# A change to a kernel

A Trainium2 kernel in Tile for eight cores. Each change is traced through the code before it is run; then its result is given, and at the end why.

## The reference

~~~python
import math
import jax, jax.numpy as jnp
from jax import lax
import numpy as np
D_MODEL = 1024
BATCH = 1
SEQ = 2048
DEPTH = 1
MIX_WIDTH = D_MODEL
CONV_WIDTH = MIX_WIDTH // 2
SSM_WIDTH = MIX_WIDTH - CONV_WIDTH
CONV_KERNEL = 31
SSM_GROUP = 16
SSM_GROUPS = SSM_WIDTH // SSM_GROUP
SSM_STATE = 64
IN_COLS = 2 * CONV_WIDTH + SSM_WIDTH
FFN_HIDDEN = ((8 * D_MODEL + 3 * 256 - 1) // (3 * 256)) * 256
DT_MIN = 1e-3
DT_MAX = 1e-1
NORM_EPS = 1e-6
kernel_name = "hybrid_conformer_s5_parallel_encoder"
def rms_norm(x, g):
    xf = x.astype(jnp.float32)
    y = xf * lax.rsqrt(jnp.mean(xf * xf, axis=-1, keepdims=True) + NORM_EPS)
    return (y * g.astype(jnp.float32)).astype(x.dtype)
def layer_norm(x, g, b):
    xf = x.astype(jnp.float32)
    mu = jnp.mean(xf, axis=-1, keepdims=True)
    var = jnp.mean(jnp.square(xf - mu), axis=-1, keepdims=True)
    y = (xf - mu) * lax.rsqrt(var + NORM_EPS)
    return (y * g.astype(jnp.float32) + b.astype(jnp.float32)).astype(x.dtype)
def depthwise_conv(h, w, b):
    c = h.shape[-1]
    y = lax.conv_general_dilated(
        h, w[:, None, :].astype(h.dtype), window_strides=(1,),
        padding=[(CONV_KERNEL // 2, CONV_KERNEL // 2)],
        dimension_numbers=("NWC", "WIO", "NWC"), feature_group_count=c)
    return y + b.astype(h.dtype)
def _linear_combine(e1, e2):
    a1, b1 = e1
    a2, b2 = e2
    return a2 * a1, a2 * b1 + b2
def s5_direction(u_c, a_re, a_im, log_dt, b_re, b_im, c_re, c_im, reverse):
    f32 = jnp.float32
    lam = lax.complex(a_re.astype(f32), a_im.astype(f32))
    dt = jnp.exp(log_dt.astype(f32))[:, None]
    a_bar = jnp.exp(lam * dt)
    b_bar = ((a_bar - 1.0) / lam)[:, :, None] * lax.complex(b_re.astype(f32), b_im.astype(f32))
    bu = jnp.einsum("blgh,gph->blgp", u_c, b_bar)
    a_seq = jnp.broadcast_to(a_bar, (1, u_c.shape[1]) + a_bar.shape)
    _, states = lax.associative_scan(_linear_combine, (a_seq, bu), reverse=reverse, axis=1)
    c_mat = lax.complex(c_re.astype(f32), c_im.astype(f32))
    return jnp.real(jnp.einsum("blgp,ghp->blgh", states, c_mat))
def s5_mixer(u, a_re, a_im, log_dt, b_re, b_im, c_re, c_im, d_skip, glu_w, glu_b):
    bsz, length, _ = u.shape
    uf = u.astype(jnp.float32).reshape(bsz, length, SSM_GROUPS, SSM_GROUP)
    u_c = uf.astype(jnp.complex64)
    y_fwd = s5_direction(u_c, a_re[0], a_im[0], log_dt[0], b_re[0], b_im[0], c_re[0], c_im[0], False)
    y_bwd = s5_direction(u_c, a_re[1], a_im[1], log_dt[1], b_re[1], b_im[1], c_re[1], c_im[1], True)
    y = (y_fwd + y_bwd).reshape(bsz, length, SSM_WIDTH) + d_skip.astype(jnp.float32) * uf.reshape(bsz, length, SSM_WIDTH)
    z = jax.nn.gelu(y)
    z = z * jax.nn.sigmoid(z @ glu_w.astype(jnp.float32) + glu_b.astype(jnp.float32))
    return z.astype(u.dtype)
def setup_float32(seed: int = 0) -> dict:
    key = jax.random.key(0)
    ks = jax.random.split(key, 24)
    f32 = jnp.float32
    L2 = (DEPTH, 2)
    def nrm(k, shape, scale):
        return jax.random.normal(k, shape, f32) * scale
    def gain(k, shape):
        return 1.0 + 0.05 * jax.random.normal(k, shape, f32)
    n_idx = jnp.arange(SSM_STATE, dtype=f32)
    a_im_base = jnp.broadcast_to(math.pi * n_idx, L2 + (SSM_GROUPS, SSM_STATE))
    return {
        "x": jax.random.normal(ks[0], (BATCH, SEQ, D_MODEL), f32),
        "mix_norm_pre": gain(ks[1], (DEPTH, D_MODEL)),
        "mix_norm_post": gain(ks[2], (DEPTH, D_MODEL)),
        "w_in": nrm(ks[3], (DEPTH, D_MODEL, IN_COLS), D_MODEL ** -0.5),
        "conv_dw_w": nrm(ks[4], (DEPTH, CONV_KERNEL, CONV_WIDTH), CONV_KERNEL ** -0.5),
        "conv_dw_b": nrm(ks[5], (DEPTH, CONV_WIDTH), 0.02),
        "conv_ln_g": gain(ks[6], (DEPTH, CONV_WIDTH)),
        "conv_ln_b": nrm(ks[7], (DEPTH, CONV_WIDTH), 0.02),
        "ssm_a_re": -0.5 + 0.01 * jax.random.normal(ks[8], L2 + (SSM_GROUPS, SSM_STATE), f32),
        "ssm_a_im": a_im_base + 0.01 * jax.random.normal(ks[9], L2 + (SSM_GROUPS, SSM_STATE), f32),
        "ssm_log_dt": jax.random.uniform(ks[10], L2 + (SSM_GROUPS,), f32, math.log(DT_MIN), math.log(DT_MAX)),
        "ssm_b_re": nrm(ks[11], L2 + (SSM_GROUPS, SSM_STATE, SSM_GROUP), (2 * SSM_GROUP) ** -0.5),
        "ssm_b_im": nrm(ks[12], L2 + (SSM_GROUPS, SSM_STATE, SSM_GROUP), (2 * SSM_GROUP) ** -0.5),
        "ssm_c_re": nrm(ks[13], L2 + (SSM_GROUPS, SSM_GROUP, SSM_STATE), (2 * SSM_STATE) ** -0.5),
        "ssm_c_im": nrm(ks[14], L2 + (SSM_GROUPS, SSM_GROUP, SSM_STATE), (2 * SSM_STATE) ** -0.5),
        "ssm_d": nrm(ks[15], (DEPTH, SSM_WIDTH), 1.0),
        "ssm_glu_w": nrm(ks[16], (DEPTH, SSM_WIDTH, SSM_WIDTH), SSM_WIDTH ** -0.5),
        "ssm_glu_b": nrm(ks[17], (DEPTH, SSM_WIDTH), 0.02),
        "w_out": nrm(ks[18], (DEPTH, MIX_WIDTH, D_MODEL), MIX_WIDTH ** -0.5),
        "ffn_norm_pre": gain(ks[19], (DEPTH, D_MODEL)),
        "ffn_norm_post": gain(ks[20], (DEPTH, D_MODEL)),
        "ffn_w_gate": nrm(ks[21], (DEPTH, D_MODEL, FFN_HIDDEN), D_MODEL ** -0.5),
        "ffn_w_up": nrm(ks[22], (DEPTH, D_MODEL, FFN_HIDDEN), D_MODEL ** -0.5),
        "ffn_w_down": nrm(ks[23], (DEPTH, FFN_HIDDEN, D_MODEL), FFN_HIDDEN ** -0.5),
    }
def reference_float32(x, mix_norm_pre, mix_norm_post, w_in, conv_dw_w, conv_dw_b, conv_ln_g, conv_ln_b,
              ssm_a_re, ssm_a_im, ssm_log_dt, ssm_b_re, ssm_b_im, ssm_c_re, ssm_c_im, ssm_d,
              ssm_glu_w, ssm_glu_b, w_out, ffn_norm_pre, ffn_norm_post, ffn_w_gate, ffn_w_up,
              ffn_w_down):
    for layer in range(DEPTH):
        h = rms_norm(x, mix_norm_pre[layer])
        proj = h @ w_in[layer]
        conv_val = proj[..., :CONV_WIDTH]
        conv_gate = proj[..., CONV_WIDTH:2 * CONV_WIDTH]
        u = proj[..., 2 * CONV_WIDTH:]
        c = conv_val * jax.nn.sigmoid(conv_gate)
        c = depthwise_conv(c, conv_dw_w[layer], conv_dw_b[layer])
        c = jax.nn.silu(layer_norm(c, conv_ln_g[layer], conv_ln_b[layer]))
        s = s5_mixer(u, ssm_a_re[layer], ssm_a_im[layer], ssm_log_dt[layer], ssm_b_re[layer],
                     ssm_b_im[layer], ssm_c_re[layer], ssm_c_im[layer], ssm_d[layer],
                     ssm_glu_w[layer], ssm_glu_b[layer])
        mixed = jnp.concatenate([c, s.astype(c.dtype)], axis=-1) @ w_out[layer]
        x = x + rms_norm(mixed, mix_norm_post[layer])
        h = rms_norm(x, ffn_norm_pre[layer])
        f = (jax.nn.silu(h @ ffn_w_gate[layer]) * (h @ ffn_w_up[layer])) @ ffn_w_down[layer]
        x = x + rms_norm(f, ffn_norm_post[layer])
    return x
_drawn_inputs = setup_float32
def setup_float32(seed=0):
    import zlib
    import numpy as np
    out = dict(_drawn_inputs(seed))
    spreads = {}
    factors = {'conv_ln_b': 4.017,
     'ssm_a_re': 200.0,
     'ssm_glu_b': 8.0,
     'ssm_a_im': 34.608,
     'ssm_log_dt': 37.296,
     'ssm_b_re': 48.248,
     'ssm_b_im': 48.28,
     'ssm_c_re': 47.488,
     'ssm_c_im': 48.432}
    for name, (base, spread) in spreads.items():
        noise = np.random.default_rng([zlib.crc32(name.encode()), seed]).standard_normal(out[name].shape)
        drawn = base * np.exp(spread * noise) if base else spread * noise
        out[name] = __import__('jax').numpy.asarray(drawn.astype(out[name].dtype))
    for name, factor in factors.items():
        out[name] = (out[name] * factor).astype(out[name].dtype)
    return out
def setup_inputs():
    return {k: jnp.asarray(v).astype(jnp.bfloat16) for k, v in setup_float32(0).items()}
def reference(**inputs):
    out = reference_float32(**{k: v.astype(jnp.float32) for k, v in inputs.items()})
    return jax.tree.map(lambda v: v.astype(jnp.bfloat16), out)
~~~

## The kernel

This version passes the check below. Parts that the changes do not touch are left out, as marked.

~~~python
import contextlib
import numpy as np
import ml_dtypes
import concourse.bass as bass
import concourse.tile as tile
from concourse import mybir
from concourse.libnrt import PhysicalAddress, get_dma_mask_from_physical, logical_to_physical_core_id
F32 = mybir.dt.float32
BF16 = mybir.dt.bfloat16
ALU = mybir.AluOpType
ACTF = mybir.ActivationFunctionType
NB = 2
T = 8 * NB
NC = 2048 // T
NK = T + 1 + NC
EPS = 1e-6
TWO_PI = 2.0 * np.pi
SIN_SCALE = 6.283185
MAGIC = 1.5 * 2.0 ** 23
def input_shard_spec():
    return {}
def kernel(tc, ins, outs):
    nc = tc.nc
    out = outs[0]
    PE, DVE, ACT, POOL = nc.tensor, nc.vector, nc.scalar, nc.gpsimd
# ... lines 26 to 31 left out
    kk_np = np.tile(np.concatenate([np.arange(T + 1), T * np.arange(NC)]).astype(np.float32)[None], (128, 1))
    consts_np = np.concatenate([ident_np, mask8_np, shift_np, kk_np], axis=1).astype(ml_dtypes.bfloat16)
    NCON = consts_np.shape[1]
    consts_d = nc.inline_tensor(consts_np, name="consts_d")
    sync_dep = mybir.DependencyInfo(mybir.DependencyClass.Sync, mybir.DependencyReason.SCHED_ONLY)
    def after(load, inst):
        tc.add_manual_dep(load.ins, inst.ins.name, sync_dep, reason="keeps the DMA engines free for a send")
    with tc.sbuf_pool(name="sb", bufs=1) as sb, \
# ... lines 40 to 44 left out
        def bank(dt=F32, cols=512):
            return psp.tile([128, cols], dt, name="ps", tag="ps")
        def slow(eng, out_, in_):
            return eng.dma_start(out=out_, in_=in_, allow_slow_non_contiguous=True)
        def chan_vec(name, n, behind=None):
            t_ = sb.tile([128, n], BF16, name="v_" + name)
            ld = slow(nc.sync, t_[:], ins[name][0].rearrange("(k p) -> p k", p=128))
            if behind is not None:
                after(ld, behind)
            return t_
        def chan_load(name, pat, behind):
            t_ = sb.tile([128, 4], BF16, name="v_" + name)
            after(slow(nc.sync, t_[:], ins[name][0].rearrange(pat, c=4)), behind)
            return t_
        QO, QN = 16, 48
        QW = QN + 15
        T0 = ea.tile([8, QW, 8], BF16, name="T0")
# ... lines 62 to 66 left out
        consts = sb.tile([128, NCON], BF16, name="consts")
# ... lines 68 to 73 left out
        X = sb.tile([128, 2, 1024], BF16, name="X")
# ... lines 75 to 79 left out
        def win_load(sec, parts=2):
            win[sec] = ea.tile([128, 8, 512], BF16, name=f"win{sec}")
            for h in range(parts):
                win_half(sec, h)
        def win_half(sec, h):
            ks = slice(4 * h, 4 * h + 4)
            return nc.sync.dma_start(out=win[sec][:, ks], in_=winv[:, ks, sec:sec + 512])
        win_u = [ea.tile([128, 4, 512], BF16, name=f"win_u{i}") for i in range(2)]
        def win_u_load(i):
            nc.sync.dma_start(out=win_u[i][:], in_=winv[:, 4 * i:4 * i + 4, 1024:1536])
        a_raw = sb.tile([128, 2, 4], BF16, name="a_raw")
        ldt = sb.tile([128, 4], BF16, name="ldt")
        Bt = ea.tile([128, 2, 4, 16], BF16, name="Bt")
        Crow = ea.tile([128, 2, 64], BF16, name="Crow")
# ... lines 94 to 104 left out
        half_pi = sb.tile([128, 1], F32, name="half_pi")
        POOL.memset(half_pi[:], float(np.pi / 2))
        mhalf = sb.tile([128, 2], F32, name="mhalf")
        POOL.memset(mhalf[:], -0.5)
        mask8f = sb.tile([128, 8], F32, name="mask8f")
        POOL.tensor_copy(out=mask8f[:], in_=mask8)
        ones = sb.tile([128, 128], BF16, name="ones")
# ... lines 112 to 123 left out
        dc0 = sb.tile([16, 4], BF16, name="dc0")
# ... lines 125 to 128 left out
        Tq = ea.tile([128, QN, 8], BF16, name="Tq")
        cbias = sb.tile([128, 4], BF16, name="cbias")
# ... lines 131 to 137 left out
        junk = sb.tile([128, 1024], BF16, name="junk")
        def rstd_of(ss, parts, eps, name):
            r = wk.tile([128, 1], F32, name="rs_" + name)
            m = wk.tile([128, 1], F32, name="rm_" + name)
            if parts == 2:
                DVE.scalar_tensor_tensor(out=m[:], in0=ss[:, 0:1], scalar=eps, in1=ss[:, 1:2],
                                         op0=ALU.add, op1=ALU.add)
            else:
                DVE.tensor_scalar(out=m[:], in0=ss[:, 0:1], scalar1=eps, scalar2=None, op0=ALU.add)
            POOL.tensor_tensor(out=r[:], in0=m[:], in1=mhalf[:, 0:1], op=ALU.pow)
            return r
        def square_sum(src, ss, i, j=0):
            ACT.activation(out=junk[:, j:j + src.shape[-1]], in_=src, func=ACTF.Square, scale=1.0 / 32,
                           accum_out=ss[:, i:i + 1])
        def diagonal(r):
            d = wk.tile([128, 128], BF16, name="dgx")
            DVE.tensor_scalar(out=d[:], in0=ident, scalar1=r[:, 0:1], scalar2=None, op0=ALU.mult)
            return d
        def transposed(xs, d):
            pt = (bank(), bank())
            for k in range(8):
                PE.matmul(pt[k // 4][:, k % 4 * 128:(k % 4 + 1) * 128], lhsT=xs[:, k * 128:(k + 1) * 128], rhs=d[:],
                          start=True, stop=True)
            return pt
        def evacuate_v(pt, dst, t, g):
            DVE.tensor_tensor(out=dst[:, 0:4, t * 128:(t + 1) * 128],
                              in0=pt[0][:, 0:512].rearrange("p (k n) -> p k n", k=4),
                              in1=g[:, 0:4].unsqueeze(2).to_broadcast([128, 4, 128]), op=ALU.mult)
        def evacuate_a(pt, dst, t, gf):
            for k in range(4, 8):
                ACT.activation(out=dst[:, k, t * 128:(t + 1) * 128], in_=pt[1][:, (k - 4) * 128:(k - 3) * 128],
                               func=ACTF.Copy, scale=gf[:, k:k + 1])
        def evacuate(pt, dst, t, g, gf):
            evacuate_v(pt, dst, t, g)
            evacuate_a(pt, dst, t, gf)
        def warm(n):
            wb = bank()
            for _ in range(n):
                PE.matmul(wb[:], lhsT=ident, rhs=consts[:, 0:512], start=True, stop=True)
        warm(7)
        gpre_f = sb.tile([128, 8], F32, name="gpre_f")
        hT = ea.tile([128, 8, 256], BF16, name="hT")
        sqs = [sb.tile([128, 2], F32, name=f"sqx{t}") for t in range(2)]
        npar = [0]
        def par(n=4, nm=None):
            npar[0] += 1
            return sb.tile([128, n], F32, name=nm or f"par{npar[0]}")
        def tt(o, a, b, op, eng=DVE):
            eng.tensor_tensor(out=o, in0=a, in1=b, op=op)
        def ts(o, a, s1, s2, o0, o1=None, eng=DVE):
            if o1 is None:
                eng.tensor_scalar(out=o, in0=a, scalar1=s1, scalar2=None, op0=o0)
            else:
                eng.tensor_scalar(out=o, in0=a, scalar1=s1, scalar2=s2, op0=o0, op1=o1)
        are, aim = a_raw[:, 0, :], a_raw[:, 1, :]
        xr, th, trn, rnd, fr, afr, sh, ch, lm, tmp, den = (par() for _ in range(11))
        mag = ea.tile([128, 4, T + 1], F32, name="mag")
        ang = ea.tile([128, 4, NK], F32, name="ang")
        angr = ea.tile([128, 4, NK], F32, name="angr")
        absa = ea.tile([128, 4, NK], F32, name="absa")
        Sn = ea.tile([128, 4, T + 1], F32, name="Sn")
        Cs = ea.tile([128, 4, T + 1], F32, name="Cs")
        Cb = ea.tile([128, 4, NC], BF16, name="Cb")
        S2 = ea.tile([128, 4, 2, NC], BF16, name="S2")
# ... lines 202 to 205 left out
        dt_ = sb.tile([128, 4], F32, name="dt_")
        rst = []
        junk_v = sb.tile([128, 512], BF16, name="junk_v")
# ... lines 209 to 221 left out
        ACT.preload_act_table_set("silu_and_others")
        ts(trn[:], trn[:], float(1.0 / TWO_PI), None, ALU.mult)
        dgs.append(diagonal(rst[1]))
        ts(rnd[:], trn[:], MAGIC, -MAGIC, ALU.add, ALU.add)
# ... lines 226 to 240 left out
        uT = ea.tile([128, 4, 256], BF16, name="uT")
        cT = ea.tile([128, 4, 256], BF16, name="cT")
        U = ea.tile([128, 4, 256], BF16, name="U")
        Cc = ea.tile([128, 4, 256], BF16, name="Cc")
        ZS = ea.tile([128, 4, 256], BF16, name="ZS")
        CS = ea.tile([128, 4, 256], BF16, name="CS")
        Zr = ea.tile([128, 4, 256], BF16, name="Zr")
        Cr = ea.tile([128, 4, 256], BF16, name="Cr")
        A2A = "R (S h) c n -> S (R h) c n"
        def win_cols(k, sec, ct):
            if sec == 1024:
                return win_u[k // 4][:, k % 4, ct * 128:(ct + 1) * 128]
            return win[sec][:, k, :].rearrange("p (a q c) -> p a c q", a=4, c=2)[:, ct // 2, ct % 2]
        with tc.collective(replica_groups=groups, shared_outs=[U[:], Cc[:], Zr[:], Cr[:]], sems=6) as cc:
            s_u, s_c, s_c3, s_d, s_z, s_k = cc.sems
            def exchange_halves(dst, src, sem, cts=slice(0, 4)):
                inc = 0
                for b in range(2):
                    r_ = slice(b * 64, b * 64 + 64)
                    inc += cc.remote_dma_broadcast_einops(dst[r_, cts], src[r_, cts], remote_sem=sem, rearrange=A2A, sizes={"h": 8})
                cc.wait_inc(sem, inc, acquire=[dst[:, cts]])
                return cc.last_trigger
            def exchange(dst, src, sem, cts=slice(0, 4)):
                inc = cc.remote_dma_broadcast_einops(dst[:, cts], src[:, cts], remote_sem=sem, rearrange=A2A, sizes={"h": 16})
                cc.wait_inc(sem, inc, acquire=[dst[:, cts]])
                return cc.last_trigger
            XS = ea.tile([128, 4, 2, NC + 2], BF16, name="XS")
            POOL.memset(XS[:, :, :, 0:1], 0.0)
            POOL.memset(XS[:, :, :, NC + 1:NC + 2], 0.0)
            CM = ea.tile([128, 8, 3, 16, 8], BF16, name="CM")
            def conv_matrix(e):
                w_ = Tq[:, :, e].rearrange("p (d t) -> p d t", t=16)[:, :, ::-1]
                POOL.tensor_tensor(out=CM[:, e], in0=w_.unsqueeze(3).to_broadcast([128, 3, 16, 8]),
                                   in1=mask8.unsqueeze(1).unsqueeze(1).to_broadcast([128, 3, 16, 8]), op=ALU.mult)
# ... lines 275 to 282 left out
            Pr = ea.tile([128, 4, T + 1], F32, name="Pr")
            Pi = ea.tile([128, 4, T + 1], F32, name="Pi")
            E1, q1, q2, w1, w2 = par(), par(), par(), par(8), par(8)
            cq2 = sb.tile([128, 2, 4], F32, name="cq2")
# ... lines 287 to 306 left out
            PrE = ea.tile([128, 4, T + 1, 16], BF16, name="PrE")
            PiE = ea.tile([128, 4, T + 1, 16], BF16, name="PiE")
            bq = ea.tile([128, 4, 2, 2, 16], BF16, name="bq")
            bt = [ea.tile([128, 2, 4, 16], F32, name=f"bt{i}") for i in range(2)]
# ... lines 311 to 316 left out
            def spread(d, P_, E_, copy):
                copy(out=E_[:, 2 * d:2 * d + 2], in_=P_[:, 2 * d:2 * d + 2].unsqueeze(3).to_broadcast([128, 2, T + 1, 16]))
            S5 = [128, 2, 2, T, 16]
            def product(o_, d, x, E_, q, w_, sel, eng=DVE):
                tt(o_[:, x], E_[:, 2 * d + x, sel].unsqueeze(1).to_broadcast([128, 2, T, 16]),
                   q[:, 2 * d + x, w_].unsqueeze(2).to_broadcast([128, 2, T, 16]), ALU.mult, eng)
# ... lines 323 to 326 left out
            tB1 = ea.tile(S5, BF16, name="tB1")
            product(tB1, 1, 0, PiE, bq, 1, slice(0, T), POOL)
            up_ = [bank() for _ in range(4)]
            def u_part(ct, ks, ts_=slice(0, 256)):
                for k in ks:
                    PE.matmul(up_[ct][:, ts_], lhsT=win_cols(k, 1024, ct), rhs=hT[:, k, ts_],
                              start=(k == 0 and ts_.start == 0), stop=(k == 7), skip_group_check=True)
# ... lines 334 to 345 left out
            gluw = ea.tile([128, 4, 512], BF16, name="gluw")
            wout = ea.tile([128, 8, 1024], BF16, name="wout")
            gpost = sb.tile([128, 1024], BF16, name="gpost")
            def wout_conv(a, behind):
                ld = nc.sync.dma_start(out=wout[a * 64:a * 64 + 64, 0:4, :].rearrange("q (b c) j -> q b c j", b=2),
                                       in_=ins["w_out"][0, 0:512].rearrange("(a b q c) j -> a q b c j", a=2, b=2, c=2)[a])
                after(ld, behind)
# ... lines 353 to 359 left out
            def conv_vec(name):
                t_ = sb.tile([128, 4], BF16, name="v_" + name)
                for a in range(2):
                    after(slow(nc.sync, t_[a * 64:a * 64 + 64].rearrange("q (b c) -> q b c", b=2),
                               ins[name][0].rearrange("(a b q c) -> a q b c", a=2, b=2, c=2)[a]), t_u)
                return t_
            cln_g, cln_b = conv_vec("conv_ln_g"), conv_vec("conv_ln_b")
            glu_b = chan_load("ssm_glu_b", "(c q) -> q c", t_u)
# ... lines 368 to 370 left out
            HC = (5, 5, 6, 6)
            wgc, wuc = [None] * 4, [None] * 4
            def ffn_tiles(i, pool):
                c0, c1 = sum(HC[:i]) * 128, sum(HC[:i + 1]) * 128
                wgc[i] = pool.tile([128, 8, c1 - c0], BF16, name=f"wg{i}", tag=f"wg{i}")
                wuc[i] = pool.tile([128, 8, c1 - c0], BF16, name=f"wu{i}", tag=f"wu{i}")
            def ffn_load(i, which, ks=slice(0, 8), behind=None):
                c0, c1 = sum(HC[:i]) * 128, sum(HC[:i + 1]) * 128
                w_, v_ = (wgc, wgv) if which == 0 else (wuc, wuv)
                ld = nc.sync.dma_start(out=w_[i][:, ks], in_=v_[:, ks, c0:c1])
                if behind is not None:
                    after(ld, behind)
            GT, OT = ([ea.tile([128, 2, 2, T, 16], BF16, name=f"{nm}{d}") for d in range(2)] for nm in ("GT", "OT"))
            def table(dst, d, q, sel, op, eng=DVE, tB=None):
                tA = wk.tile(S5, BF16, name="tA")
                made = tB is not None
                tB = tB if made else wk.tile(S5, BF16, name="tB")
                for x in range(2):
                    product(tA, d, x, PrE, q, 0, sel, eng)
                if not made:
                    for x in range(2):
                        product(tB, d, x, PiE, q, 1, sel, eng)
                tt(dst[d][:], tA[:], tB[:], op, eng)
            rev = slice(T - 1, None, -1)
            rr = ea.tile([128, 2, 2, 2, NC], F32, name="rr")
            G = [ea.tile([128, 2, NB, 128], BF16, name=f"G{x}") for x in range(4)]
            def g_part(x):
                p = bank(BF16, 2 * NB * 128)
                for ri in range(2):
                    for i in range(NB):
                        o = (ri * NB + i) * 128
                        PE.transpose(p[:, o:o + 128], GT[x // 2][:, x % 2, ri, 8 * i:8 * i + 8, :].rearrange("p k h -> p (k h)"), ident)
                ACT.copy(out=G[x][:].rearrange("p a b c -> p (a b c)"), in_=p[:])
# ... lines 404 to 407 left out
            def gate(ct, j, sec, ks=range(8)):
                for k in ks:
                    for a in range(2):
                        o = j * 256 + a * 128
                        for b in range(2):
                            PE.matmul(gp[ct][b * 64:b * 64 + 64, o:o + 128], lhsT=win_cols(k, sec, 4 * a + ct),
                                      rhs=hT[:, k, b::2], start=(k == 0 and a == 0), stop=(k == 7), tile_position=(0, b * 64),
                                      skip_group_check=True)
            tgs = [None] * 4
            def gate_tanh(ct):
                tg = ea.tile([128, 256], F32, name=f"tg{ct}")
                ACT.activation(out=tg[:], in_=gp[ct][:, 0:256], func=ACTF.Tanh, scale=0.5)
                tgs[ct] = tg
# ... lines 421 to 432 left out
            cq = ea.tile([128, 4, 2, 2, 16], BF16, name="cq")
# ... lines 434 to 437 left out
            def spread_decay(cp):
                POOL.tensor_copy(out=rr[:, cp].rearrange("p d r m -> p d (r m)"),
                                 in_=mag[:, cp::2, T:T + 1].to_broadcast([128, 2, 2 * NC]))
            spread_decay(0)
            ts(cq[:, :, 0, 1], cq[:, :, 1, 0], -1.0, None, ALU.mult, eng=POOL)
            POOL.tensor_copy(out=cq[:, :, 1, 1], in_=cq[:, :, 0, 0])
            Dd = ea.tile([16, 4, 16], BF16, name="Dd")
# ... lines 445 to 456 left out
            Vs = ea.tile([128, 2, 2, 2, NC], BF16, name="Vs")
# ... lines 458 to 471 left out
            for cp in range(2):
                for d in range(2):
                    vv = vbs[cp][:, 2 * d * NC:(2 * d + 2) * NC].rearrange("p (r m) -> p r m", r=2)
                    ACT.copy(out=Vs[:, cp, d], in_=vv if d == 0 else vv[:, :, ::-1])
            Vm = ea.tile([128, 2, 2, 2, NC], BF16, name="Vm")
            Vt = ea.tile([128, 2, 2, 2, NC], BF16, name="Vt")
            zz = ea.tile([128, 2, 2, 2, NC], BF16, name="zz")
# ... lines 479 to 482 left out
            def demodulate(cp):
                tt(Vm[:, cp], Vs[:, cp], coef[cp][0], ALU.mult)
                tt(Vt[:, cp], Vs[:, cp, :, ::-1, :], coef[cp][1], ALU.mult)
                tt(Vm[:, cp], Vm[:, cp], Vt[:, cp], ALU.add)
            def scan(cp):
                DVE.tensor_tensor_scan(out=fl(zz[:, cp]), data0=fl(rr[:, cp]), data1=fl(Vm[:, cp]), initial=0.0,
                                       op0=ALU.mult, op1=ALU.add)
            def modulate(cp):
                tt(Vm[:, cp], zz[:, cp], coef[cp][0], ALU.mult)
                tt(Vt[:, cp], zz[:, cp, :, ::-1, :], coef[cp][1], ALU.mult)
                tt(XS[:, cp, :, 1:NC + 1], Vm[:, cp, 0], Vt[:, cp, 0], ALU.subtract)
                tt(XS[:, 2 + cp, :, NC:0:-1], Vm[:, cp, 1], Vt[:, cp, 1], ALU.subtract)
            def value(ct):
                gate(ct, 1, 0)
            def gated(ct):
                DVE.scalar_tensor_tensor(out=cT[:, ct, :], in0=tgs[ct][:], scalar=1.0, in1=gp[ct][:, 256:512],
                                         op0=ALU.add, op1=ALU.mult)
            w = (NB - 1) * 128
            def m_part(cp):
                mp = [bank(), bank()]
                for d in range(2):
                    x = 2 * d + cp
                    gblk = slice(T - 8, T) if d == 0 else slice(0, 8)
                    oblk = slice(0, T - 8) if d == 0 else slice(8, T)
                    for ri in range(2):
                        for c2 in range(2):
# ... lines 509 to 518 left out
            for d in range(2):
                for ct in range(4):
                    x, c2 = 2 * d + ct // 2, ct % 2
                    pr = slice(c2 * 64, c2 * 64 + 64)
                    blk = slice(T - 8, T) if d == 0 else slice(0, 8)
                    o = x * 16
                    for ri in range(2):
# ... lines 526 to 529 left out
            KL = ea.tile([128, 2, 64], BF16, name="KL")
# ... lines 531 to 538 left out
            def conv_matrices(hs):
                for h in hs:
                    w_ = Tq[:, :, 5:8].rearrange("p (d t) e -> p e d t", t=16)[:, :, :, ::-1]
                    ACT.activation(out=CM[:, 5:8, :, :, h], in_=w_, func=ACTF.Copy, scale=mask8f[:, h:h + 1])
# ... lines 543 to 545 left out
            M = ea.tile([128, 4, 2 * NB - 1, 128], BF16, name="M")
# ... lines 547 to 574 left out
            lngf = sb.tile([128, 2, 4], F32, name="lngf")
            POOL.tensor_copy(out=lngf[:, 0], in_=cln_g[:])
            POOL.tensor_copy(out=lngf[:, 1], in_=cln_b[:])
            gbh = sb.tile([128, 4], F32, name="gbh")
            ts(gbh[:], glu_b[:], 0.5, None, ALU.mult, eng=POOL)
            gfpre_f = sb.tile([128, 8], F32, name="gfpre_f")
            POOL.tensor_copy(out=gfpre_f[:], in_=gf_pre[:])
# ... lines 582 to 591 left out
            for cp in range(2):
                for d in range(2):
                    x = 2 * d + cp
                    off = 0 if d == 0 else 2
                    for ri in range(2):
                        for i in range(NB):
# ... lines 598 to 607 left out
            def conv(ct):
                p = bank()
                for b in range(2):
                    for n_, d in enumerate((0, -1, 1)):
                        lo, hi = max(0, -d), 128 - max(0, d)
                        for a in range(2):
                            PE.matmul(p[a * 64:a * 64 + 64, b * 128 + lo:b * 128 + hi],
                                      lhsT=CM[:, 4 * a + ct, d + 1, 8 * b:8 * b + 8, :].rearrange("p t h -> p (t h)"),
                                      rhs=Cc[:, ct, a * 128 + lo + d:a * 128 + hi + d], start=(n_ == 0), stop=(n_ == 2),
                                      tile_position=(0, a * 64), skip_group_check=True)
                ACT.activation(out=CS[:, ct, :].rearrange("p (m b) -> p b m", b=2),
                               in_=p[:, 0:256].rearrange("p (b m) -> p b m", b=2), func=ACTF.Identity, scale=0.5, bias=cbias[:, ct:ct + 1])
# ... lines 620 to 628 left out
            for n in (64, 32):
                q = 128 // n
                gfpp[n] = sb.tile([128, 1024 // q], BF16, name=f"gfpp{n}")
# ... lines 632 to 637 left out
            xc = ea.tile([128, 4, 256], BF16, name="xc", tag="uT")
            sq = ea.tile([128, 4, 256], BF16, name="sq", tag="cT")
            Zh = ea.tile([128, 4, 256], BF16, name="Zh", tag="Vt")
            for cp in range(2):
                ts(Zh[:, 2 * cp:2 * cp + 2], Zr[:, 2 * cp:2 * cp + 2], 0.5, None, ALU.mult)
            mixs = ea.tile([128, 4, 256], BF16, name="mixs", tag="Cc")
            mixc = ea.tile([128, 4, 256], BF16, name="mixc", tag="U")
            def glu(jt):
                p = bank()
                for ct in range(4):
                    PE.matmul(p[:, 0:256], lhsT=gluw[:, ct, jt * 128:(jt + 1) * 128],
                              rhs=Zr[:, ct, :], start=(ct == 0), stop=(ct == 3))
                gth = ea.tile([128, 256], BF16, name=f"gth{jt}", tag=f"tg{jt}")
                ACT.activation(out=gth[:], in_=p[:, 0:256], func=ACTF.Tanh, scale=0.5, bias=gbh[:, jt:jt + 1])
                return gth
            def glu_mul(jt, gth):
                DVE.scalar_tensor_tensor(out=mixs[:, jt, :], in0=gth[:], scalar=1.0, in1=Zh[:, jt, :],
                                         op0=ALU.add, op1=ALU.mult)
            mo = [[bank() for _ in range(2)] for _ in range(2)]
            def wout_part(t, k0, k1, hfs=range(2)):
                for hf, k in [(hf, k) for hf in hfs for k in range(k0, k1)]:
                    mx = mixs if k < 4 else mixc
                    PE.matmul(mo[t][hf][:], lhsT=mx[:, k % 4, t * 128:(t + 1) * 128],
                              rhs=wout[:, (k + 4) % 8, hf * 512:(hf + 1) * 512], start=(k == 0), stop=(k == 7))
            mups, vaps, lrps, vrs = ([None] * 2 for _ in range(4))
            tok = [slice(0, 128), slice(128, 256)]
            def mean(t):
                mups[t] = bank()
                for ct in range(4):
                    PE.matmul(mups[t][:, 0:128], lhsT=ones[:], rhs=Cr[:, ct, tok[t]], start=(ct == 0), stop=(ct == 3))
            def centre(t):
                mu = wk.tile([128, 128], BF16, name="mu")
                DVE.tensor_copy(out=mu[:], in_=mups[t][:, 0:128])
                tt(xc[:, :, tok[t]], Cr[:, :, tok[t]], mu[:].unsqueeze(1).to_broadcast([128, 4, 128]), ALU.subtract)
            def squares(t):
                tt(sq[:, :, tok[t]], xc[:, :, tok[t]], xc[:, :, tok[t]], ALU.mult)
            def variance(t):
                vaps[t] = bank()
                for ct in range(4):
                    PE.matmul(vaps[t][:, 0:1], lhsT=sq[:, ct, tok[t]], rhs=ones[:, 0:1], start=(ct == 0), stop=(ct == 3))
                va = wk.tile([128, 1], F32, name="va")
                vrs[t] = wk.tile([128, 1], BF16, name="vr")
                ts(va[:], vaps[t][:, 0:1], EPS, None, ALU.add)
                POOL.tensor_tensor(out=vrs[t][:], in0=va[:], in1=mhalf[:, 0:1], op=ALU.pow)
            def row_rstd(t):
                lrps[t] = bank()
                PE.matmul(lrps[t][:, 0:128], lhsT=vrs[t][:].to_broadcast([128, 128]), rhs=ident, start=True, stop=True)
                for hf in range(2):
                    cs2 = slice(2 * hf, 2 * hf + 2)
                    tt(xc[:, cs2, tok[t]], xc[:, cs2, tok[t]], lrps[t][:, 0:128].unsqueeze(1).to_broadcast([128, 2, 128]), ALU.mult)
                    if t == 0 or hf == 0:
                        for ct in (2 * hf, 2 * hf + 1):
                            ACT.activation(out=mixc[:, ct, tok[t]], in_=xc[:, ct, tok[t]], func=ACTF.Silu,
                                           scale=lngf[:, 0, ct:ct + 1], bias=lngf[:, 1, ct:ct + 1])
                    else:
                        for ct in (2 * hf, 2 * hf + 1):
                            ts(xc[:, ct, tok[t]], xc[:, ct, tok[t]], lngf[:, 0, ct:ct + 1], lngf[:, 1, ct:ct + 1], ALU.mult, ALU.add)
                        ACT.activation(out=mixc[:, cs2, tok[t]], in_=xc[:, cs2, tok[t]], func=ACTF.Silu)
            def columns_x():
                pt = bank()
                for k in range(4, 8):
                    PE.matmul(pt[:, (k - 4) * 128:(k - 3) * 128], lhsT=X[:, 0, k * 128:(k + 1) * 128],
                              rhs=ident, start=(k == 4), stop=False, skip_group_check=True)
                return pt
            def columns_m(pt):
                d = diagonal(r1[0])
                for k in range(4, 8):
                    PE.matmul(pt[:, (k - 4) * 128:(k - 3) * 128], lhsT=gpb[0][:, k * 128:(k + 1) * 128],
                              rhs=d[:], start=False, stop=(k == 7), skip_group_check=True)
            def half_residual(t, hf):
                DVE.scalar_tensor_tensor(out=X1[:, t, HS[hf]], in0=gpb[t][:, HS[hf]], scalar=r1[t][:, 0:1],
                                         in1=X[:, t, HS[hf]], op0=ALU.mult, op1=ALU.add)
            def columns(t, ks):
                pt = bank(BF16, 1024)
                for k in ks:
                    PE.transpose(pt[:, k % 4 * 128:(k % 4 + 1) * 128], X1[:, t, k * 128:(k + 1) * 128], ident)
                return pt
            def gained(t):
                for hf in range(2):
                    square_sum(mo[t][hf][:], sums[t][0], hf, hf * 512)
                DVE.tensor_tensor(out=gpb[t][:, HS[0]], in0=mo[t][0][:], in1=gpost[:, HS[0]], op=ALU.mult)
                r1[t] = rstd_of(sums[t][0], 2, EPS, "p")
                DVE.tensor_tensor(out=gpb[t][:, HS[1]], in0=mo[t][1][:], in1=gpost[:, HS[1]], op=ALU.mult)
            gths = [glu(jt) for jt in range(4)]
            for jt in range(3):
                glu_mul(jt, gths[jt])
            ACT.preload_act_table_set("silu_and_others")
            mean(0)
            mean(1)
            centre(0)
            glu_mul(3, gths[3])
            squares(0)
            centre(1)
            wout_part(0, 0, 3)
            variance(0)
            squares(1)
            wout_part(0, 3, 4)
            wout_part(1, 0, 2, [0])
            variance(1)
            row_rstd(0)
            wout_part(1, 2, 4, [0])
            wout_part(1, 0, 2, [1])
            row_rstd(1)
            wout_part(1, 2, 4, [1])
            wout_part(0, 4, 8)
            wout_part(1, 4, 8, [0])
            xts = columns_x()
            wout_part(1, 4, 6, [1])
            HS = [slice(0, 512), slice(512, 1024)]
            sums = [[wk.tile([128, 2], F32, name=nm) for nm in ("pss", "ssn")] for t in range(2)]
            X1 = sb.tile([128, 2, 1024], BF16, name="X1")
            gpb = [sb.tile([128, 1024], BF16, name=f"gpb{t}") for t in range(2)]
            r1, r2 = [None] * 2, [None] * 2
            gained(0)
            columns_m(xts)
            half_residual(0, 0)
            wout_part(1, 6, 8, [1])
            xts = (columns(0, range(4)), xts)
        early_stack.close()
        la = late_stack.enter_context(tc.sbuf_pool(name="la", bufs=1, reuse_waits="tile"))
        for i in (2, 3):
            ffn_tiles(i, la)
            ffn_load(i, 0)
            ffn_load(i, 1)
        wd = la.tile([128, 22, 1024], BF16, name="wd")
        for i in range(2):
            nc.sync.dma_start(out=wd[:, i * 11:(i + 1) * 11, :], in_=wdv[:, i * 11:(i + 1) * 11, :])
        NS = 5
        hid = la.tile([128, 22, 256], BF16, name="hid")
        hps = {}
        def up_gate(ht, ns):
            p = hps.setdefault(ht, None) or bank()
            hps[ht] = p
            ci = next(i for i in range(4) if ht < sum(HC[:i + 1]))
            ho = ht - sum(HC[:ci])
            for j, w_ in enumerate((wgc[ci], wuc[ci])):
                for k in range(8):
                    PE.matmul(p[:, j * 256 + ns.start:j * 256 + ns.stop], lhsT=w_[:, k, ho * 128:(ho + 1) * 128],
                              rhs=h2T[:, k, ns], start=(k == 0), stop=(k == 7))
        def hidden(ht):
            p = hps[ht]
            sg = wk.tile([128, 256], F32, name="sg")
            DVE.tensor_tensor(out=sg[:], in0=p[:, 0:256], in1=R2[:], op=ALU.mult)
            ACT.activation(out=sg[:], in_=sg[:], func=ACTF.Silu)
            DVE.tensor_tensor(out=hid[:, ht, :], in0=sg[:], in1=p[:, 256:512], op=ALU.mult)
        h2T = la.tile([128, 8, 256], BF16, name="h2T")
        def residual_squares(t):
            for hf in range(2):
                square_sum(X1[:, t, HS[hf]], sums[t][1], hf, hf * 512)
        evacuate_a(xts, h2T, 0, gfpre_f)
        evacuate_v(xts, h2T, 0, gf_pre)
        gained(1)
        half_residual(1, 0)
        half_residual(1, 1)
        for ht in range(NS):
            hps[ht] = bank()
        def up_gate_k(ht, k):
            for jj, w_ in enumerate((wgc[0], wuc[0])):
                PE.matmul(hps[ht][:, jj * 256:jj * 256 + 128], lhsT=w_[:, k, ht * 128:(ht + 1) * 128],
                          rhs=h2T[:, k, 0:128], start=(k == 4 and jj == 0), stop=(k == 3), skip_group_check=True)
        for hts in (range(NS - 1), (NS - 1,)):
            for k in (4, 5):
                for ht in hts:
                    up_gate_k(ht, k)
        for k in (6, 7, 0, 1, 2, 3):
            for ht in range(NS):
                up_gate_k(ht, k)
            if k == 1:
                pt = (columns(1, range(4)), columns(1, range(4, 8)))
        evacuate(pt, h2T, 1, gf_pre, gfpre_f)
        residual_squares(1)
        half_residual(0, 1)
        residual_squares(0)
        ones_1 = la.tile([128, 128], BF16, name="ones_1")
        POOL.memset(ones_1[:], 1.0)
        R2 = la.tile([128, 256], F32, name="R2")
        dg = [[la.tile([128, 128], BF16, name=f"dg{t}{i}") for i in range(2)] for t in range(2)]
        r2c = la.tile([128, 2], F32, name="r2c")
        for t in range(2):
            r2[t] = rstd_of(sums[t][1], 2, EPS, "n")
            DVE.tensor_scalar(out=dg[t][0][:], in0=ident, scalar1=r2[t][:, 0:1], scalar2=None, op0=ALU.mult)
            DVE.scalar_tensor_tensor(out=dg[t][1][:], in0=ident, scalar=r2[t][:, 0:1], in1=dg[t][0][:],
                                     op0=ALU.mult, op1=ALU.subtract)
            DVE.tensor_copy(out=r2c[:, t:t + 1], in_=r2[t][:])
        def row_scales():
            rb = bank()
            for t in range(2):
                for i in range(2):
                    PE.matmul(rb[:, t * 128:(t + 1) * 128], lhsT=ones_1[:], rhs=dg[t][i][:], start=(i == 0), stop=(i == 1))
            ACT.copy(out=R2[:], in_=rb[:, 0:256])
        for ht in range(NS):
            up_gate(ht, slice(128, 256))
        row_scales()
        for ht in range(NS):
            hidden(ht)
        for ht in range(NS, 22):
            up_gate(ht, slice(0, 256))
            hidden(ht)
        ACT.preload_act_table_set("sqrt_and_others")
        eps_t = sb.tile([128, 1], F32, name="eps_t")
        POOL.memset(eps_t[:], EPS)
        pairs = {}
        for n in (64, 32):
            q = 128 // n
            pairs[n] = sb.tile([128, 128], BF16, name=f"pairs{n}")
            for c in range(q):
                o = slice(c * n, (c + 1) * n)
                POOL.tensor_copy(out=pairs[n][:, o], in_=ident[:, 0:n])
                for c2 in range(1, q):
                    POOL.tensor_tensor(out=pairs[n][:, o], in0=pairs[n][:, o], in1=ident[:, c2 * n:(c2 + 1) * n], op=ALU.add)
        pairs_f = sb.tile([128, 128], F32, name="pairs_f")
        POOL.tensor_copy(out=pairs_f[:], in_=pairs[32][:])
        pieces = [(0, 64), (64, 64), (128, 64), (192, 32), (224, 32)]
        NP = len(pieces)
        X1p = [la.tile([128, 8 * n], BF16, name=f"X1p{b}") for b, (_, n) in enumerate(pieces)]
        r2p = la.tile([128, NP], F32, name="r2p")
        for b, (t0, n) in enumerate(pieces):
            ph = slice(t0 % 128, t0 % 128 + n)
            for c in range(128 // n):
                o = slice(c * n, (c + 1) * n)
                nc.sync.dma_start(out=X1p[b][o, :], in_=X1[ph, t0 // 128, c * 8 * n:(c + 1) * 8 * n])
                slow(POOL, r2p[o, b:b + 1], r2c[ph, t0 // 128:t0 // 128 + 1])
        r2q = la.tile([128, NP], F32, name="r2q")
        finp = [la.tile([128, 8 * n], BF16, name=f"finp{b}") for b, (_, n) in enumerate(pieces)]
        everyp = [sb.tile([128, 8, 8 * n] if b + 1 < NP else [128, 2, 1024], BF16, name=f"everyp{b}", tag=("wg0", "wu0", "wg1", "wu1", "everyp4")[b])
                  for b, (_, n) in enumerate(pieces)]
        with tc.collective(replica_groups=groups, shared_outs=[e_[:] for e_ in everyp], sems=2 * NP) as cc:
            def to_root(dst, src, sems, rows=None):
                for arm in tc.SwitchCoreId([mybir.EngineType.Pool], n=128):
                    rank = arm.logical % 8
                    phys = [logical_to_physical_core_id(arm.logical - rank + r, arm.node_id_4) for r in range(8)]
                    masks = [get_dma_mask_from_physical(p_, phys[0]) for p_ in phys]
                    root = PhysicalAddress.from_phys(phys[0], node_id=arm.node_id_4)
                    if rows is None:
                        moves = [(dst[:, rank, :], src)]
                    else:
                        o = rank % 4 * rows
                        moves = [(dst[o:o + rows, rank // 4, c * 8 * rows:(c + 1) * 8 * rows], src[c * rows:(c + 1) * rows, :])
                                 for c in range(128 // rows)]
                    for d_, s_ in moves:
                        cc.remote_dma(d_, s_, remote_sem=sems[rank // 4], pid=root.pnc,
                                      routing_id=root.rid, dma_engine_mask=masks[rank])
                    if rank == 0:
                        for i in range(2):
                            cc.wait_inc(sems[i], len(moves) * sum(m_.bit_count() for m_ in masks[4 * i:4 * i + 4]),
                                        acquire=[dst[:, 4 * i:4 * i + 4, :] if rows is None else dst[:, i, :]])
            def down(b, ks):
                t0, n = pieces[b]
                for k in ks:
                    for c in range(128 // n):
                        PE.matmul(fps[b][c * n:(c + 1) * n, 0:8 * n], lhsT=hid[:, k, t0:t0 + n],
                                  rhs=wd[:, k, c * 8 * n:(c + 1) * 8 * n], start=(k == 0), stop=(k == 21),
                                  tile_position=(0, c * n))
            def store(b, part):
                t0, n = pieces[b]
                q = 128 // n
                ov = out[0, 8 * t0:8 * (t0 + n), :].rearrange("(p r) f -> p r f", r=8)
                eng, reg = ((nc.sync, pid), (POOL, pid_g))[part]
                if b + 1 == NP:
                    with tc.If(reg == 0):
                        eng.dma_start(out=out[0, 8 * t0:8 * (t0 + n), :].rearrange("(p hi lo) f -> hi lo p f", hi=2, lo=4)[part],
                                      in_=everyp[b][:, part, :])
                    return
                ranks = (slice(0, 4), slice(4, 8)) if n == 64 else (slice(0, 8),)
                columns = range(q) if n == 64 else range(2 * part, 2 * part + 2)
                with tc.If(reg == 0):
                    for rs_ in ranks:
                        for c in columns:
                            eng.dma_start(out=ov[:, rs_, c * 8 * n:(c + 1) * 8 * n],
                                          in_=everyp[b][c * n:(c + 1) * n, rs_, :])
            fps = [bank() for b in range(NP)]
            down(0, range(22))
            for b, (t0, n) in enumerate(pieces):
                fp = fps[b][:, 0:8 * n]
                ssp = wk.tile([128, 1], F32, name="ssp")
                ACT.activation(out=r2q[:, b:b + 1], in_=r2p[:, b:b + 1], func=ACTF.Square)
                square_sum(fp, ssp, 0)
                halves = [ssp]
                if b + 1 < NP:
                    halves = [wk.tile([128, 1], BF16, name=f"half{i}") for i in range(2)]
                    DVE.tensor_copy(out=halves[0][:], in_=ssp[:])
                    tt(halves[1][:], ssp[:], halves[0][:], ALU.subtract)
                if b + 1 < NP:
                    down(b + 1, range(8))
                sp_ = bank()
                for i, part in enumerate(halves):
                    PE.matmul(sp_[:, 0:1], lhsT=(pairs[n] if b + 1 < NP else pairs_f)[:], rhs=part[:],
                              start=(i == 0), stop=(i + 1 == len(halves)))
                rmp = wk.tile([128, 1], F32, name="rmp")
                rp = wk.tile([128, 1], F32, name="rp")
                ACT.activation(out=rmp[:], in_=sp_[:, 0:1], func=ACTF.Sqrt, scale=r2q[:, b:b + 1], bias=eps_t[:])
                tpp = la.tile([128, 512], F32, name="tpp", bufs=2)
                DVE.scalar_tensor_tensor(out=tpp[:, 0:8 * n], in0=fp, scalar=r2p[:, b:b + 1], in1=gfpp[n][:],
                                         op0=ALU.mult, op1=ALU.mult)
                DVE.reciprocal(out=rp[:], in_=rmp[:])
                DVE.scalar_tensor_tensor(out=finp[b][:], in0=tpp[:, 0:8 * n], scalar=rp[:, 0:1], in1=X1p[b][:],
                                         op0=ALU.mult, op1=ALU.add)
                if b + 1 < NP:
                    down(b + 1, range(8, 22))
                to_root(everyp[b], finp[b][:], cc.sems[2 * b:2 * b + 2], None if b + 1 < NP else n)
                store(b, 0)
                if b + 1 == NP:
                    store(NP - 2, 1)
                    store(NP - 1, 1)
~~~

## The check

Each version is built for the chip and then run in the instruction-level simulator with its race detector on. The run must end, and the outputs must be finite and agree with the reference within bounds. A version can fail by a data race, a semaphore race, a deadlock, NaN or inf, wrong values, a read of memory that it has not written, or a refusal by the build. The simulator fills memory that was never written with NaN and refuses most reads of bytes that still belong to an earlier tile. Tile gives a tile its slot at its first write; tiles of one tag take their slots in the order in which the code first writes them, while other ready work may be reordered; a deadlock over slots is found when the kernel is built.

## Change 1, to the kernel above

~~~diff
--- before.py
+++ after.py
@@ -847,7 +847,7 @@
                     POOL.tensor_tensor(out=pairs[n][:, o], in0=pairs[n][:, o], in1=ident[:, c2 * n:(c2 + 1) * n], op=ALU.add)
         pairs_f = sb.tile([128, 128], F32, name="pairs_f")
         POOL.tensor_copy(out=pairs_f[:], in_=pairs[32][:])
-        pieces = [(0, 64), (64, 64), (128, 64), (192, 32), (224, 32)]
+        pieces = [(0, 64), (64, 64), (128, 32), (160, 32), (192, 32), (224, 32)]
         NP = len(pieces)
         X1p = [la.tile([128, 8 * n], BF16, name=f"X1p{b}") for b, (_, n) in enumerate(pieces)]
         r2p = la.tile([128, NP], F32, name="r2p")
@@ -859,7 +859,7 @@
                 slow(POOL, r2p[o, b:b + 1], r2c[ph, t0 // 128:t0 // 128 + 1])
         r2q = la.tile([128, NP], F32, name="r2q")
         finp = [la.tile([128, 8 * n], BF16, name=f"finp{b}") for b, (_, n) in enumerate(pieces)]
-        everyp = [sb.tile([128, 8, 8 * n] if b + 1 < NP else [128, 2, 1024], BF16, name=f"everyp{b}", tag=("wg0", "wu0", "wg1", "wu1", "everyp4")[b])
+        everyp = [sb.tile([128, 8, 8 * n] if b + 1 < NP else [128, 2, 1024], BF16, name=f"everyp{b}", tag=("wg0", "wu0", "wg1", "wu1", "everyp4", "everyp5")[b])
                   for b, (_, n) in enumerate(pieces)]
         with tc.collective(replica_groups=groups, shared_outs=[e_[:] for e_ in everyp], sems=2 * NP) as cc:
             def to_root(dst, src, sems, rows=None):
~~~

### Trace

1. The hunks, in order.
 - `pieces` grows from five to six entries: `(128, 64)` becomes `(128, 32), (160, 32)`. `NP` goes from 5 to 6. Everything sized by `pieces` or `NP` moves with it: `X1p`, `r2p`, `r2q`, `finp`, `everyp`, `cc.sems`, `fps`, the main loop, the two `b + 1 == NP` branches and `store`.
 - The tag tuple of `everyp` gains `"everyp5"`. `everyp4` is now an ordinary `[128, 8, 256]` tile, and `everyp5` takes the last piece's `[128, 2, 1024]`.

2. Shapes per piece.
 - b=0,1 have n=64, 512 columns, q=2. b=2..5 have n=32, 256 columns, q=4.
 - `X1p` in bytes per partition was 3·1024+2·512 = 4096 and is now 2·1024+4·512 = 4096. `finp` is the same.
 - `ph` for t0=128 is 0:32, and for t0=160 it is 32:64. Both stay inside one `X1[ph, 1, ...]` plane.
 - The four 32-row blocks `o` fill all 128 partitions of `X1p[b]` and column b of `r2p`, with b at most 5 of 6. Every byte read later is written by these DMAs.

3. Is there space for the new tile? `everyp4` was 2·1024·2 = 4096 bytes and is now 8·256·2 = 4096. `everyp5` adds 4096 bytes to `sb`. The declarations of several pools and tiles, and the buffer count of `wk`, are left out, so the total cannot be formed. A refusal for space stays possible, but nothing printed shows it. The reused tags `wg1` and `wu1` hold 8·640·2 = 10240 bytes and now take only 4096 each.

4. Do six `fps` tiles overrun PSUM?
 - `fps = [bank() for b in range(NP)]` takes no slot until a first write.
 - First writes run `fps[0]`, `fps[1]` (by `down(1, range(8))`), `sp_`, `fps[2]`, `sp_`, and so on.
 - At b=2, `fps[2]`, `fps[3]` and `sp_` are in use; at b=5 only `fps[5]` and `sp_` are. The last reader of `fps[b]` is the `tpp` instruction of the same trip. The demand does not grow with `NP`.

5. Are the matmuls of the new n=32 pieces legal? `down` writes `fps[b][c*32:(c+1)*32, 0:256]` at `tile_position=(0, c * n)`, with c=0..3. That is one column tile per 32-partition quadrant. The Trainium skill's PSUM page makes the zero region a bank times the quadrants written, so the four accumulation groups are independent. The norm uses `pairs[32]` for b=2..4 and `pairs_f` for b=5. Both are built before the loop, as are `gfpp[64]` and `gfpp[32]`.

6. Semaphores: `sems=2 * NP` gives 12, and piece b takes `cc.sems[2*b:2*b+2]`, up to 10:12. For b=2..4 `rows` is None: one move per rank into `dst[:, rank, :]` of shape [128, 256] from a [128, 256] source. Ranks 0..3 count on the first semaphore and 4..7 on the second, each with its own `acquire`. For b=5, `rows` is 32 and four moves per rank are counted by `len(moves)`. No two pieces share a semaphore.

7. Does every piece reach `out`? The lines are `ranks = ... if n == 64 else (slice(0, 8),)` and `columns = range(q) if n == 64 else range(2 * part, 2 * part + 2)`.
 - b=0,1 (n=64), `store(b, 0)`: columns 0,1 of q=2, complete.
 - b=2 (n=32), `store(2, 0)`: columns 0 and 1 of q=4, that is output features 0:512.
 - b=3 (n=32), `store(3, 0)`: the same half.
 - b=4 (n=32), `store(4, 0)` writes columns 0,1, and `store(NP - 2, 1)` = `store(4, 1)` writes columns 2,3. Complete.
 - b=5: `store(5, 0)` and `store(NP - 1, 1)` write both `hi` parts. Complete.

8. Can another line write the missing half? Part 1 is called only under `if b + 1 == NP`, and only for NP-2 and NP-1. Before the change, b=3 was the sole n=32 piece ahead of the last, so that call sufficed. Now `store(2, 1)` and `store(3, 1)` are never issued. The printed code has no other DMA into `out`. With `ov = out[0, 8*t0:8*(t0+n), :]`, rows 1024..1535, features 512..1023, stay unwritten: 512·512 elements, although `everyp2` and `everyp3` hold the right values in SBUF.

9. Weighing. The missing stores are certain on every schedule. Nothing on the chip reads those output bytes, so no instruction in the run should be refused over them. Memory never written holds NaN in the simulator, so the output should carry NaN in that block; if the output buffer began as zeros, it would be wrong values instead. A refusal for the extra 4096 bytes would come earlier but is not established. The forecast is NaN in the output.

Verdict before the run: it produces NaN or inf (chance of passing: 3 in 100).

### Result

The version gave wrong values.

~~~text
AssertionError: relative error 3.537592e-01 > 2e-2
assert 0.35375917461658063 < 0.02
~~~

## Trying a fix

Steps 7 and 8 found it: `store(2, 1)` and `store(3, 1)` are never issued. The missing 512·512 elements are 1/8 of the 2048·1024 output, and sqrt(1/8) = 0.3536 fits the message's 0.35376. Pieces before `NP - 2` need all columns in part 0.

~~~diff
--- before.py
+++ after.py
@@ -900,5 +900,5 @@
                     return
                 ranks = (slice(0, 4), slice(4, 8)) if n == 64 else (slice(0, 8),)
-                columns = range(q) if n == 64 else range(2 * part, 2 * part + 2)
+                columns = range(q) if b + 2 < NP else range(2 * part, 2 * part + 2)
                 with tc.If(reg == 0):
                     for rs_ in ranks:
~~~

`store(b, 0)` now writes all q columns for b = 0..3, while b = 4 keeps its two parts, so every output byte is written once. The four sync DMAs of b = 2 and 3 read `everyp[b]` behind its `acquire` ranges and take no further tile or collective semaphore. The error's size matches the missing eighth closely, leaving little room for a second value fault. The build and the run already reached the comparison, so the remaining risk is small. Chance of passing: 95 in 100.

The patched version passed the check.

The run confirms that storing all columns of pieces 2 and 3 was enough; the patched version was not run on a chip. It cures the fault and keeps the new split. The sync DMAs of the patch are four for each of b = 2 and 3, eight in all. Its "need all columns in part 0" is one choice of two: calls of `store(b, 1)` for those pieces would serve too. That the block read as zero still rests on the size of the error.

## Why change 1 failed

The deciding rule comes from the code: an output byte that no DMA writes holds no result, even when the right value is in SBUF. Before the change the one n=32 piece ahead of the last was b=3 = `NP - 2`, which the fixed call `store(NP - 2, 1)` completed. A chip would be harmed too, because no instruction stores the block.

The trace in hindsight. Steps 7 and 8 reached the cause and the exact block, and the passing patched version bears them out. The wrong step is 9: "Memory never written holds NaN in the simulator, so the output should carry NaN in that block". It carried the rule for unwritten memory over to the `out` argument without checking that it covers an output buffer, and nothing printed says so.

The same step named the other branch, "if the output buffer began as zeros, it would be wrong values instead", and left it as the lesser one. The printed code alone does not show the initial contents of `out`, so the count in step 8 could not choose between the branches before the run. The message supports zeros, but only indirectly.

The refusal for space left open in step 3 did not occur, since the version ran to the comparison.

To carry over. When a list of pieces is re-split, run every store call for every piece and check that the parts cover the output, above all where a call names a piece by a fixed position such as `NP - 2`. An output block that no DMA writes showed up here as finite wrong values, likely zeros, and not as NaN.
